# A change to a kernel

A Trainium2 kernel in raw Bass. Each change is traced through the code before it is run; then its result is given, and at the end why.

## The inputs

From the reference program:

~~~python
D_MODEL = 1024
BATCH = 1
SEQ = 2048
DEPTH = 1
MIX_WIDTH = D_MODEL
SSM_WIDTH = MIX_WIDTH // 2
CONV_WIDTH = MIX_WIDTH - SSM_WIDTH
SSM_GROUP = 16
SSM_N_GROUPS = SSM_WIDTH // SSM_GROUP
SSM_STATE = 64
CONV_HEAD_DIM = 64
CONV_N_HEADS = CONV_WIDTH // CONV_HEAD_DIM
CONV_K = 3
DT_MIN = 0.001
DT_MAX = 0.1
EPS = 1e-6
IN_COLS = 2 * SSM_WIDTH + 4 * CONV_WIDTH
GRID_W = 64
CTX_LEN = 256
D_MIX = D_MODEL
F_WIDTH = D_MIX // 4
N_FGROUPS = 4
FGROUP_DIM = F_WIDTH // N_FGROUPS
SSD_WIDTH = D_MIX - F_WIDTH
SSD_HEAD_DIM = 64
SSD_HEADS = SSD_WIDTH // SSD_HEAD_DIM
SSD_GROUPS = 4
HEADS_PER_GROUP = SSD_HEADS // SSD_GROUPS
D_STATE = 128
BC_WIDTH = SSD_GROUPS * D_STATE
CONV_DIM = SSD_WIDTH + 2 * BC_WIDTH
D_CONV = 7
CHUNK = 128
XBC_OFF = F_WIDTH + SSD_WIDTH
IN_WIDTH = XBC_OFF + CONV_DIM + 2 * SSD_HEADS
D_FF = -(-8 * D_MODEL // (3 * 256)) * 256
N_MOD = 6
_drawn_inputs = setup_inputs
def setup_inputs(seed=0):
    out = dict(first_inputs(seed))
    for name, value in second_inputs(seed + 1).items():
        if name != "x":
            out[name + "_2"] = value
    return out
def setup_inputs(seed=0):
    import zlib
    import numpy as np
    out = dict(_drawn_inputs(seed))
    spreads = {}
    factors = {'norm_gain': 2.893,
     'ssm_a_re': 64.0,
     'ssm_a_im': 41.312,
     'ssm_log_dt': 42.488,
     'ssm_b_re': 57.32,
     'ssm_b_im': 58.176,
     'ssm_c_re': 57.928,
     'ssm_c_im': 58.424,
     'ssm_d': 3.008,
     'b_glu': 187.088,
     'ctx_2': 43.432,
     'b_ada_2': 3.463,
     'conv_b_2': 8.0,
     'd_skip_2': 5.24,
     'c_ctx_2': 4.621}
    for name, (base, spread) in spreads.items():
        noise = np.random.default_rng([zlib.crc32(name.encode()), seed]).standard_normal(out[name].shape)
        drawn = base * np.exp(spread * noise) if base else spread * noise
        out[name] = __import__('jax').numpy.asarray(drawn.astype(out[name].dtype))
    for name, factor in factors.items():
        out[name] = (out[name] * factor).astype(out[name].dtype)
    return out
~~~

## The kernel

This version passes the check below. Parts that the changes do not touch are left out, as marked.

~~~python
from contextlib import ExitStack
import math
import numpy as np
# ... lines 4 to 9 stand in the diff
D = 1024
KD = D // P
L = 2048
LC = 256
LT = L + LC
TILES = L // P
NB = 512
LB = L // NB
EPS = 1e-6
# ... lines 19 to 23 left out
QP = G1 // 2
HALF = NC8 // P
SB = 16
NSB = NC8 // SB
# ... lines 28 to 30 left out
HEADS, HD, SG, ST = 12, 64, 4, 128
HR = HEADS // SG
CONV_DIM = SW + 2 * SG * ST
XT_ = CONV_DIM // P
KC = 7
ROWLEN = 64
XBC = FW + SW
NCH = L // P
CCH = LC // P
FF = 2816
FT = FF // P
class Mem:
    def __init__(self, nc, stage):
# ... lines 44 to 49 stand in the diff
        self.sems.append(self.nc.alloc_semaphore(f"{self.stage}_{name}"))
        return self.sems[-1]
    def block(self):
        return self.stack.enter_context(self.nc.Block())
    def __enter__(self):
        self.stack.__enter__()
        return self
    def __exit__(self, *e):
        self.stack.__exit__(*e)
# ... lines 59 to 61 left out
def over(ap, shape):
    return ap.broadcast_to(list(shape))
def columns(vec, tiles):
    return vec.rearrange("(k p) -> p k", p=P)
def every_partition(vec, n=P):
    return vec.partition_broadcast(n)
def make_constants(nc, ident, ones):
    with Mem(nc, "const") as m:
        zeroed, made = m.sem("zeroed"), m.sem("made")
        block = m.block()
        @block.gpsimd
        def _(pool):
            nc.gpsimd.memset(ident[:, :], 0.0).then_inc(zeroed, 1)
            nc.gpsimd.memset(ones[:, :], 1.0).then_inc(made, 1)
            pool.wait_ge(zeroed, 1)
            nc.gpsimd.affine_select(out=ident[:, :], in_=ident[:, :], compare_op=ALU.not_equal, fill=1.0,
                                    base=0, pattern=[[-1, P]], channel_multiplier=1).then_inc(made, 1)
            pool.wait_ge(made, 2)
def norm_to_columns(nc, stage, src, tiles, dst, col0, ident, gain, modulation=None):
    with Mem(nc, stage) as m:
        x = m.sb("x", P, 2, D)
        xn = m.sb("xn", P, 2, D)
        junk = m.sb("junk", P, D)
        stat = m.sb("stat", P, 2, 4)
# ... lines 86 to 88 left out
        eps = m.sb("eps", P, 1)
        ps = [m.ps(f"ps{i}", P, KD, P) for i in range(2)]
        vec = m.sem("vec")
        loaded = [m.sem(f"loaded{i}") for i in range(2)]
        squared, rooted, inverted, scaled = m.sem("squared"), m.sem("rooted"), m.sem("inverted"), m.sem("scaled")
        turned, placed, mul_done = m.sem("turned"), m.sem("placed"), m.sem("mul_done")
        ab, eps_set = m.sem("ab"), m.sem("eps_set")
        block = m.block()
# ... lines 97 to 121 left out
        def _(dve):
# ... lines 123 to 130 left out
            with dve.Fori(0, tiles // 2) as i:
                for j in range(2):
# ... lines 133 to 138 left out
                    to = dst[:, :, bass.ds(col0 + (2 * i + j) * P, P)]
# ... lines 140 to 146 left out
        def _(pe):
            with pe.Fori(0, tiles // 2) as i:
                for j in range(2):
                    pe.wait_ge(scaled, 2 * i + j + 3)
                    pe.wait_ge(placed, 2 * i + j + 1)
                    for k in range(KD):
                        t = nc.tensor.transpose(ps[j][:, k, :], xn[:, j, k * P:(k + 1) * P], ident[:, :])
                    t.then_inc(turned, 1)
def short_convolution(nc, xn, w_in, conv_w, out_t):
    with Mem(nc, "sc") as m:
# ... lines 157 to 164 left out
        loaded = [m.sem(f"loaded{i}") for i in range(2)]
        stored, free = m.sem("stored"), m.sem("free")
        proj, h_out, z_out, drained, step, whole = (m.sem(n) for n in ("proj", "h_out", "z_out", "drained", "step", "whole"))
        block = m.block()
        H, B, C, Z = range(4)
# ... lines 170 to 240 left out
        def _(pool):
            pool.sem_inc(free, 2)
            with pool.Fori(0, CW // P // 2) as i:
                for b in range(2):
                    pool.wait_ge(whole, 2 * i + b + 1)
                    pool.dma_start(out_t[bass.ds(SSM_W // P + 2 * i + b, 1), :, :].rearrange("k p l -> p (k l)"),
                                   y[:, b, :]).then_inc(stored, 16)
                    pool.wait_ge(stored, 16 * (2 * i + b) + 16)
                    pool.sem_inc(free, 1)
def silu_projection(nc, stage, xn, w, tiles, out_t):
    with Mem(nc, stage) as m:
        wt = m.sb("wt", P, 2, KD, P)
        sg = m.sb("sg", P, 2, NB)
        y = m.sb("y", P, 2, L)
        ps = [m.ps(f"ps{i}", P, NB) for i in range(2)]
        loaded = [m.sem(f"loaded{i}") for i in range(2)]
        stored, free = m.sem("stored"), m.sem("free")
        proj, gated, done = m.sem("proj"), m.sem("gated"), m.sem("done")
        block = m.block()
        wv = w.rearrange("(k p) c -> p k c", p=P)
        @block.sync
        def _(sp):
            with sp.Fori(0, tiles // 2) as i:
                for b in range(2):
                    sp.wait_ge(proj, (2 * i + b + 1) * LB)
                    sp.dma_start(wt[:, b, :, :], wv[:, :, bass.ds((2 * i + b) * P, P)]).then_inc(loaded[b], 16)
# ... lines 267 to 279 left out
        def _(act):
            nc.scalar.preload_act_table(ACT.Sigmoid)
            with act.Fori(0, tiles // 2) as i:
                for b in range(2):
                    for n in range(LB):
                        t = (2 * i + b) * LB + n
                        act.wait_ge(proj, t + 2 * LB + 1)
                        act.wait_ge(done, t + 1)
                        nc.scalar.activation(sg[:, n % 2, :], ps[n % 2][:, :], ACT.Sigmoid).then_inc(gated, 1)
        @block.vector
        def _(dve):
            dve.sem_inc(done, 2)
            with dve.Fori(0, tiles // 2) as i:
                for b in range(2):
                    dve.wait_ge(free, 2 * i + b + 1)
                    for n in range(LB):
                        dve.wait_ge(gated, (2 * i + b) * LB + n + 1)
                        nc.vector.tensor_tensor(y[:, b, n * NB:(n + 1) * NB], ps[n % 2][:, :], sg[:, n % 2, :], ALU.mult)\
                          .then_inc(done, 1)
        @block.gpsimd
        def _(pool):
            pool.sem_inc(free, 2)
            with pool.Fori(0, tiles // 2) as i:
                for b in range(2):
                    pool.wait_ge(done, (2 * i + b + 1) * LB + 2)
                    pool.dma_start(out_t[bass.ds(2 * i + b, 1), :, :].rearrange("k p l -> p (k l)"),
                                   y[:, b, :]).then_inc(stored, 16)
                    pool.wait_ge(stored, 16 * (2 * i + b) + 16)
                    pool.sem_inc(free, 1)
# ... lines 309 to 338 left out
        block = m.block()
# ... lines 340 to 366 left out
        def _(act):
            act.wait_ge(par, 96)
            nc.scalar.activation(sc[:, DT, :], dt[:, :], ACT.Exp).then_inc(act_done, 1)
            act.wait_ge(for_act, 1)
            nc.scalar.activation(sc[:, MAG, :], sc[:, X, :], ACT.Exp).then_inc(act_done, 1)
            act.wait_ge(for_act, 2)
            nc.scalar.activation(sc[:, SIN, :], sc[:, R, :], ACT.Sin).then_inc(act_done, 1)
            nc.scalar.activation(sc[:, COS, :], sc[:, N, :], ACT.Sin).then_inc(act_done, 1)
        @block.gpsimd
        def _(pool):
            nc.gpsimd.memset(kp[:, :, :], 0.0).then_inc(k_pad, 1)
# ... lines 378 to 525 left out
        loaded, cut, proj, kept, turned, placed = (m.sem(n) for n in ("loaded", "cut", "proj", "kept", "turned", "placed"))
        block = m.block()
        N = T8 // 2
        @block.sync
        def _(sp):
            sp.dma_start(w[:, :, :], w_u.rearrange("(k p) c -> p k c", p=P)).then_inc(loaded, 16)
# ... lines 532 to 584 left out
        made, kept, link, zero = (m.sem(n) for n in ("made", "kept", "link", "zero"))
        block = m.block()
        @block.tensor
        def _(pe):
            for r in range(QP):
                if r >= 4:
                    pe.wait_ge(kept, r - 3)
                for ri in range(2):
                    for g in range(2):
                        mm = nc.tensor.matmul(ps[r % 4][S1 * g:S1 * g + S1, ri, :], vw[:, ri, r, S1 * g:S1 * g + S1],
                                              uc[:, 2 * r + g, :], start=True, stop=True)
                mm.then_inc(made, 1)
        @block.scalar
        def _(act):
            for r in range(QP):
                act.wait_ge(made, r + 1)
                nc.scalar.activation(st[:, :, r, 1:NC8], ps[r % 4][:, :, 0:NC8 - 1], ACT.Copy).then_inc(kept, 1)
# ... lines 602 to 648 left out
        made, kept, turned, placed = (m.sem(n) for n in ("made", "kept", "turned", "placed"))
        block = m.block()
# ... lines 651 to 689 left out
        def _(dve):
            for half in range(HALF):
                to = yt[:, :, half * P * T8:(half + 1) * P * T8].rearrange("p t (c j) -> p t j c", j=T8)
                for j in range(T8):
                    dve.wait_ge(turned, half * T8 + j + 1)
                    nc.vector.tensor_copy(to[:, :, j, :], pst[j % 2][:, :, :]).then_inc(placed, 1)
def s5_gate(nc, yt, w_glu, b_glu, silu_z, out_t):
    KS = SSM_W // P
    with Mem(nc, "glu") as m:
        w = m.sb("w", P, KS, SSM_W)
        bias = m.sb("bias", P, KS)
        z = m.sb("z", P, 2, L)
        o = m.sb("o", P, 2, L)
        sg = m.sb("sg", P, 2, NB)
        ps = [m.ps(f"ps{i}", P, NB) for i in range(2)]
        loaded, biased = m.sem("loaded"), m.sem("biased")
        z_in = [m.sem(f"z_in{i}") for i in range(2)]
        stored = [m.sem(f"stored{i}") for i in range(2)]
        proj, gated, half_done, done = (m.sem(n) for n in ("proj", "gated", "half_done", "done"))
        block = m.block()
# ... lines 710 to 762 left out
        xr = m.sb("xr", P, 2, D)
        h = m.sb("h", P, 2, D)
        o = m.sb("o", P, 2, D)
        junk = m.sb("junk", P, D)
        stat = m.sb("stat", P, 2, 4)
        eps = m.sb("eps", P, 1)
        ps = [m.ps(f"ps{i}", P, D) for i in range(2)]
        w_in, eps_set = m.sem("w_in"), m.sem("eps_set")
        y_in = [m.sem(f"y_in{i}") for i in range(2)]
        x_in = [m.sem(f"x_in{i}") for i in range(2)]
        proj, added, squared, rooted, inverted, normed, stored, free = (
            m.sem(n) for n in ("proj", "added", "squared", "rooted", "inverted", "normed", "stored", "free"))
        block = m.block()
        rows_in = x.rearrange("(t p) d -> t p d", p=P)
        rows_out = x2.rearrange("(t p) d -> t p d", p=P)
# ... lines 778 to 839 left out
def modulations(nc, c, c_ctx, w_ada, b_ada, mod):
    NM = 6 * D
# ... lines 842 to 844 left out
        sg = m.sb("sg", P, KD, 2)
        row = m.sb("row", 2, NM)
        bias = m.sb("bias", 2, NM)
        ps = [m.ps(f"ps{i}", 2, NB) for i in range(2)]
        c_in, b_in, gated, ready = (m.sem(n) for n in ("c_in", "b_in", "gated", "ready"))
        loaded = [m.sem(f"loaded{i}") for i in range(2)]
        proj, added, stored = m.sem("proj"), m.sem("added"), m.sem("stored")
        block = m.block()
# ... lines 853 to 866 left out
        def _(act):
            act.wait_ge(c_in, 32)
            nc.scalar.activation(sg[:, :, :], cc[:, :, :], ACT.Sigmoid).then_inc(gated, 1)
# ... lines 870 to 895 left out
        bias = m.sb("bias", P, XT_)
        rows, half = L // ROWLEN, KC // 2
# ... lines 898 to 903 left out
        blocks = [(n * NB, NB) for n in range(LB)] + [(L, LC)]
        ps = [m.ps(f"ps{n}", P, NB) for n in range(len(blocks))]
        taps_in, padded = m.sem("taps_in"), m.sem("padded")
        loaded = [m.sem(f"loaded{i}") for i in range(2)]
        proj, kept, tap, silu, stored, free = (m.sem(n) for n in ("proj", "kept", "tap", "silu", "stored", "free"))
        block = m.block()
# ... lines 910 to 912 left out
        def _(sp):
            sp.dma_start(taps[:, :, :], conv_w.rearrange("(t p) k -> p t k", p=P)).then_inc(taps_in, 16)
            sp.dma_start(bias[:, :], columns(conv_b, XT_), allow_slow_non_contiguous=True).then_inc(taps_in, 16)
            with sp.Fori(0, XT_ // 2) as i:
                for b in range(2):
                    sp.wait_ge(proj, (2 * i + b + 1) * NBL)
                    sp.dma_start(wt[:, b, :, :], wv[:, :, bass.ds((2 * i + b) * P, P)]).then_inc(loaded[b], 16)
# ... lines 920 to 987 left out
def decays(nc, h_t, w_dt, dt_bias, a_log, decay_rows, totals, decay_cols, ident):
    R2 = 64
    CH = LT // P
    with Mem(nc, "dec") as m:
        w = m.sb("w", P, KD, R2)
        bias, al = m.sb("bias", R2, 1), m.sb("al", R2, 1)
# ... lines 994 to 996 left out
        cols = m.sb("cols", P, CH, 3, R2)
        blocks = [(n * NB, NB) for n in range(LB)] + [(L, LC)]
        ps = [m.ps(f"ps{n}", R2, NB) for n in range(len(blocks))]
        pst = [m.ps(f"pst{n}", P, 3, R2) for n in range(2)]
        zeroed, loaded, proj, kept, link, exped, ready, turned, placed, stored = (
            m.sem(n) for n in ("zeroed", "loaded", "proj", "kept", "link", "exped", "ready", "turned", "placed", "stored"))
        block = m.block()
# ... lines 1004 to 1027 left out
        def _(pool):
            nc.gpsimd.memset(w[:, :, :], 0.0).then_inc(zeroed, 1)
            nc.gpsimd.memset(bias[:, :], 0.0).then_inc(zeroed, 1)
            nc.gpsimd.memset(al[:, :], 0.0).then_inc(zeroed, 1)
# ... lines 1032 to 1046 left out
        def _(act):
            act.wait_ge(loaded, 96)
            nc.scalar.activation(al[:, :], al[:, :], ACT.Exp).then_inc(exped, 1)
            act.wait_ge(kept, 1)
            nc.scalar.activation(e[:, :], n_[:, :], ACT.Exp).then_inc(exped, 1)
            act.wait_ge(kept, 2)
            nc.scalar.activation(wgt[:, :], wgt[:, :], ACT.Exp).then_inc(exped, 1)
            nc.scalar.activation(etot[:, :], tot[:, :], ACT.Exp).then_inc(exped, 2)
# ... lines 1055 to 1106 left out
        mm = nc.tensor.matmul(pss[:, g // 2, (g % 2) * HR * HD:(g % 2 + 1) * HR * HD], rows[:, XR + g, :],
                              xw[:, g * HR:(g + 1) * HR, :].rearrange("p h d -> p (h d)"), start=True, stop=True)
# ... lines 1109 to 1121 left out
        loaded, turned, kept, weighted, made, link = (m.sem(n) for n in ("loaded", "turned", "kept", "weighted", "made", "link"))
        block = m.block()
        work = [(0, 0, hf, True), (0, 1, hb, True), (1, 0, hf, False), (1, 1, hb, False)]
        @block.sync
        def _(sp):
            for c in range(CCH):
                sp.dma_start(xc[:, c, :, :], xbc[0:TS, :, L + c * P:L + (c + 1) * P].rearrange("k p l -> p k l")).then_inc(loaded, 16)
                sp.dma_start(dc[:, c, :, :].rearrange("p a b -> p (a b)"), decay_cols[NCH + c, :, :]).then_inc(loaded, 16)
            sp.dma_start(dec[:, :, :].rearrange("p c h -> p (c h)"), every_partition(totals.rearrange("c h -> (c h)")))\
              .then_inc(loaded, 16)
# ... lines 1132 to 1142 left out
        def _(act):
            for c in range(CCH):
                act.wait_ge(turned, c + 1)
                if c:
                    act.wait_ge(made, 2 * c)
                nc.scalar.activation(rows[:, :, :], pst[:, 0:TS, :], ACT.Copy).then_inc(kept, 1)
# ... lines 1149 to 1185 left out
        start, turned, kept, weighted, made, decayed, ahead, stored, free, begun = (
            m.sem(n) for n in ("start", "turned", "kept", "weighted", "made", "decayed", "ahead", "stored", "free", "begun"))
        loaded = [m.sem(f"loaded{i}") for i in range(2)]
        block = m.block()
# ... lines 1190 to 1219 left out
        def _(act):
            act.sem_inc(kept, 2)
            with act.Fori(0, NCH // 2) as i:
                for b in range(2):
                    t = 2 * i + b
                    act.wait_ge(turned, t + 3)
                    act.wait_ge(made, t + 1)
                    nc.scalar.activation(rows[:, b, :, :], pst[b][:, 0:TS, :], ACT.Copy).then_inc(kept, 1)
# ... lines 1228 to 1270 left out
def ssd_outputs(nc, xbc, silu_z, decay_rows, totals, decay_cols, d_skip, hf, hb_in, y_t, ident, ones):
# ... lines 1272 to 1274 left out
    with Mem(nc, "so") as m:
# ... lines 1276 to 1286 left out
        cs = m.sb("cs", P, H2, P)
# ... lines 1288 to 1296 left out
        start, masks, begun = m.sem("start"), m.sem("masks"), m.sem("begun")
        loaded = [m.sem(f"loaded{i}") for i in range(2)]
        stored = [m.sem(f"stored{i}") for i in range(2)]
# ... lines 1300 to 1303 left out
        block = m.block()
        A, DT, W = 64, 0, 128
# ... lines 1306 to 1379 left out
        def _(dve):
# ... lines 1381 to 1390 left out
            with dve.Fori(0, NCH // 2) as i:
                for b in range(2):
# ... lines 1393 to 1425 left out
                    for k in range(XR):
                        last = nc.vector.scalar_tensor_tensor(out=y[:, b, k, :], in0=xc[:, b, k, :], scalar=skip[:, k:k + 1],
# ... lines 1428 to 1432 left out
        def _(pool):
# ... lines 1434 to 1440 left out
            with pool.Fori(0, NCH // 2) as i:
                for b in range(2):
# ... lines 1443 to 1446 left out
                    for x, hh, n in heads[HEADS:]:
                        last = nc.gpsimd.tensor_scalar(seg[:, n, :], decay[:, b, n, :], dc[:, b, A + 32 * x + hh:A + 32 * x + hh + 1],
# ... lines 1449 to 1469 left out
def fourier_mix(nc, h_t, w_u, over_b, over_c, over_a, y_t):
# ... lines 1471 to 1474 left out
    with Mem(nc, "fo") as m:
# ... lines 1476 to 1486 left out
        psg = [m.ps(f"psg{i}", P, FT2, 2 * P) for i in range(2)]
        psh = [m.ps(f"psh{i}", P, FT2, 2 * P) for i in range(2)]
        psy = [m.ps(f"psy{i}", P, FT2, P) for i in range(2)]
        (loaded, cut, proj, kept_u, made_g, kept_g, cut_g, made_h, kept_h, made_y, kept_y, stored) = (m.sem(n) for n in (
            "loaded", "cut", "proj", "kept_u", "made_g", "kept_g", "cut_g", "made_h", "kept_h", "made_y", "kept_y", "stored"))
        block = m.block()
# ... lines 1493 to 1520 left out
        def _(dve):
# ... lines 1522 to 1533 left out
            with dve.Fori(0, B // 2) as i:
                for b in range(2):
# ... lines 1536 to 1539 left out
                    to = y[:, :, :].rearrange("p t (k1 k2) -> p t k1 k2", k2=B)[:, :, :, bass.ds(t, 1)].rearrange("p t a b -> p t (a b)")
# ... lines 1541 to 1576 left out
def output_rows_2(nc, y_t, w_out, g_ssd, g_post, gate, x2, x3, ones):
    KF = FW // P
    KS = SW // P
    with Mem(nc, "or2") as m:
        w = m.sb("w", P, KD, D)
        gs = m.sb("gs", P, KS)
        gg = m.sb("gg", P, 2, D)
        y = m.sb("y", P, 2, KD, P)
        sq = m.sb("sq", P, 2, KS, P)
        xr = m.sb("xr", P, 2, D)
        h = m.sb("h", P, 2, D)
        o = m.sb("o", P, 2, D)
        junk = m.sb("junk", P, D)
        stat = m.sb("stat", P, 2, 8)
        eps = m.sb("eps", P, 1)
# ... lines 1592 to 1594 left out
        w_in, eps_set, scaled_w = m.sem("w_in"), m.sem("eps_set"), m.sem("scaled_w")
        y_in = [m.sem(f"y_in{i}") for i in range(2)]
        x_in = [m.sem(f"x_in{i}") for i in range(2)]
        (squared_y, summed, root_y, f_out, proj_f, proj, inv, mixed, squared, rooted, normed, added, stored, free) = (
            m.sem(n) for n in ("squared_y", "summed", "root_y", "f_out", "proj_f", "proj", "inv", "mixed", "squared", "rooted",
                               "normed", "added", "stored", "free"))
        block = m.block()
        rows_in = x2.rearrange("(t p) d -> t p d", p=P)
        rows_out = x3.rearrange("(t p) d -> t p d", p=P)
# ... lines 1604 to 1642 left out
        def _(act):
# ... lines 1644 to 1646 left out
            with act.Fori(0, TILES // 2) as i:
                for b in range(2):
# ... lines 1649 to 1659 left out
                    nc.scalar.activation(stat[:, b, 3:4], stat[:, b, 2:3], ACT.Sqrt, scale=1.0 / D, bias=eps[:, :]).then_inc(rooted, 1)
        @block.vector
        def _(dve):
            nc.vector.memset(eps[:, :], EPS).then_inc(eps_set, 1)
# ... lines 1664 to 1666 left out
            nc.vector.tensor_tensor(gg[:, 0, :], gg[:, 0, :], gg[:, 1, :], ALU.mult).then_inc(scaled_w, 1)
            dve.wait_ge(scaled_w, KS + 1)
            dve.sem_inc(mixed, 2)
            dve.sem_inc(added, 2)
            with dve.Fori(0, TILES // 2) as i:
                for b in range(2):
                    t = 2 * i + b
                    dve.wait_ge(root_y, t + 1)
                    nc.vector.reciprocal(stat[:, b, 1:2], stat[:, b, 0:1]).then_inc(inv, 1)
                    dve.wait_ge(inv, 2 * t + 1)
                    dve.wait_ge(proj, t + 3)
                    dve.wait_ge(f_out, t + 2)
                    nc.vector.scalar_tensor_tensor(out=h[:, b, :], in0=pss[b][:, :], scalar=stat[:, b, 1:2], in1=h[:, b, :],
                                                   op0=ALU.mult, op1=ALU.add).then_inc(mixed, 1)
                    dve.wait_ge(rooted, t + 1)
                    nc.vector.reciprocal(stat[:, b, 4:5], stat[:, b, 3:4]).then_inc(inv, 1)
                    dve.wait_ge(inv, 2 * t + 2)
                    dve.wait_ge(free, t + 1)
                    nc.vector.scalar_tensor_tensor(out=o[:, b, :], in0=h[:, b, :], scalar=stat[:, b, 4:5], in1=gg[:, 0, :],
                                                   op0=ALU.mult, op1=ALU.mult).then_inc(normed, 1)
                    dve.wait_ge(normed, t + 1)
                    dve.wait_ge(x_in[b], 16 * i + 16)
                    nc.vector.tensor_tensor(o[:, b, :], o[:, b, :], xr[:, b, :], ALU.add).then_inc(added, 1)
        @block.gpsimd
        def _(pool):
            pool.sem_inc(free, 2)
            with pool.Fori(0, TILES // 2) as i:
                for b in range(2):
                    t = 2 * i + b
                    pool.wait_ge(added, t + 3)
# ... lines 1697 to 1827 stand in the diff
        make_constants(nc, ident, ones)
        modulations(nc, d["c_2"][0], d["c_ctx_2"], d["w_ada_2"][0], d["b_ada_2"][0], d["s_mod"])
        w_in = d["w_in"][0]
        with Mem(nc, "m1") as m1:
            uc = m1.sb("uc", P, G1, NC8)
            with Mem(nc, "m1a") as m2:
                xn = m2.sb("xn", P, KD, L)
                norm_to_columns(nc, "n1", d["x"][0], TILES, xn, 0, ident, d["norm_gain"][0])
                silu_projection(nc, "z1", xn, w_in[:, SSM_W:2 * SSM_W], SSM_W // P, d["s_z1"])
# ... lines 1837 to 1850 left out
        mod, modc = (lambda i: d["s_mod"][0, i * D:(i + 1) * D]), (lambda i: d["s_mod"][1, i * D:(i + 1) * D])
        with Mem(nc, "m3") as m3:
# ... lines 1853 to 1856 left out
            convolved_projection(nc, ht, w_in2[:, XBC:XBC + CONV_DIM], d["conv_w_2"][0], d["conv_b_2"][0], d["s_xbc"])
            decays(nc, ht, w_in2[:, XBC + CONV_DIM:], d["dt_bias_2"][0], d["a_log_2"][0], d["s_decay_rows"],
                   d["s_totals"], d["s_decay_cols"], ident)
            fourier_mix(nc, ht, w_in2[:, 0:FW], d["t_over_b"], d["t_over_c"], d["t_over_a"], d["s_y2"])
        with Mem(nc, "m4") as m4:
            hf, hb = m4.sb("hf", P, HEADS, HD), m4.sb("hb", P, HEADS, HD)
            context_states(nc, d["s_xbc"], d["s_totals"], d["s_decay_cols"], hf[:, :, :], hb[:, :, :], ident)
            backward_states(nc, d["s_xbc"], d["s_totals"], d["s_decay_cols"], hb, d["s_hb"], ident)
# ... lines 1865 to 1875 stand in the diff
    "s_z2": (SW // P, P, L), "s_xbc": (XT_, P, LT), "s_decay_rows": (LT // P, 2 * HEADS, P), "s_totals": (LT // P, 2 * HEADS),
    "s_decay_cols": (LT // P, P, 3 * 64), "s_hb": (NCH, P, HEADS * HD), "s_y2": (KD, P, L), "s_x3": (L, D),
}
_INS = ["x", "norm_gain", "w_in", "ssm_a_re", "ssm_a_im", "ssm_log_dt", "ssm_b_re", "ssm_b_im", "ssm_c_re", "ssm_c_im",
        "ssm_d", "w_glu", "b_glu", "conv_w", "w_out", "final_norm_gain", "c_2", "ctx_2", "c_ctx_2", "w_ada_2", "b_ada_2",
        "g_pre_mix_2", "g_post_mix_2", "g_pre_ffn_2", "g_post_ffn_2", "w_in_2", "conv_w_2", "conv_b_2", "dt_bias_2",
        "a_log_2", "d_skip_2", "g_ssd_2", "w_out_2", "w_gate_2", "w_up_2", "w_down_2"]
def kernel(**inputs):
# ... lines 1884 to 1892 left out
    for name, shape in SCRATCH.items():
# ... lines 1894 to 1898 left out
~~~

## The check

Each version is built for the chip and then run in the instruction-level simulator with its race detector on. The run must end, and the outputs must be finite and agree with the reference within bounds. A version can fail by a data race, a semaphore race, a deadlock, NaN or inf, wrong values, a read of memory that it has not written, or a refusal by the build. The simulator fills memory that was never written with NaN and refuses most reads of bytes that still belong to an earlier tile.

## Change 1, to the kernel above

~~~diff
--- before.py
+++ after.py
@@ -4,6 +4,7 @@
 import concourse.bass as bass
 from concourse import mybir
 F32 = mybir.dt.float32
+F32R = mybir.dt.float32r
 ALU = mybir.AluOpType
 ACT = mybir.ActivationFunctionType
 P = 128
@@ -44,6 +45,8 @@
         self.nc, self.stage, self.stack, self.sems = nc, stage, ExitStack(), []
     def sb(self, name, *shape):
         return self.stack.enter_context(self.nc.sbuf_tensor(f"{self.stage}_{name}", list(shape), F32))
+    def sb_r(self, name, *shape):
+        return self.stack.enter_context(self.nc.sbuf_tensor(f"{self.stage}_{name}", list(shape), F32R))
     def ps(self, name, *shape):
         return self.stack.enter_context(self.nc.psum_tensor(f"{self.stage}_{name}", list(shape), F32))
     def sem(self, name):
@@ -1697,131 +1700,331 @@
                     pool.dma_start(rows_out[bass.ds(t, 1), :, :].rearrange("t p d -> p (t d)"), o[:, b, :]).then_inc(stored, 16)
                     pool.wait_ge(stored, 16 * t + 16)
                     pool.sem_inc(free, 1)
-def feed_forward(nc, h_t, w_gate, w_up, w_down, g_post, gate, x3, out):
+def feed_forward(nc, x3, g_pre, shift, scale, w_gate, w_up, w_down, g_post, gate, out, ident):
     RT = NB // P
     DH = D // 2
+    NF = 2 * FT
+    PIECES = 4
     with Mem(nc, "ff") as m:
-        wg = m.sb("wg", P, 2, 2, KD, P)
-        wd = m.sb("wd", P, 4, DH)
+        hraw = m.sb("hraw", P, KD, P)
+        hb_lo, hb_hi = m.sb_r("hb_lo", P, KD, NB), m.sb_r("hb_hi", P, KD, NB)
+        wg = m.sb("wg", P, 2, KD, P)
+        wg_lo, wg_hi = m.sb_r("wg_lo", P, 2, 2, KD, P), m.sb_r("wg_hi", P, 2, 2, KD, P)
+        wd = m.sb("wd", P, PIECES, DH)
+        wd_lo, wd_hi = m.sb_r("wd_lo", P, PIECES, DH), m.sb_r("wd_hi", P, PIECES, DH)
+        a_lo = m.sb_r("a_lo", P, PIECES, NB)
+        a_hi = m.sb_r("a_hi", P, PIECES, NB)
         act_t = m.sb("act", P, FT, NB)
         sg = m.sb("sg", P, 2, NB)
-        gg = m.sb("gg", P, 2, D)
-        xr = m.sb("xr", P, RT, D)
+        gg = m.sb("gg", P, D)
+        xt = m.sb("xt", P, 2, D)
+        xr = m.sb("xr", P, 2, D)
         h = m.sb("h", P, RT, D)
-        stat = m.sb("stat", P, RT, 4)
-        junk = m.sb("junk", P, D)
+        ncol = m.sb("ncol", P, 3, KD)
+        nstat = m.sb("nstat", P, 2, 4)
+        stat = m.sb("stat", P, RT, 5)
         eps = m.sb("eps", P, 1)
         psg = [m.ps(f"psg{i}", P, 2, NB) for i in range(2)]
         psd = [m.ps(f"psd{i}", P, NB) for i in range(RT)]
-        start, eps_set = m.sem("start"), m.sem("eps_set")
+        start, ready = m.sem("start"), m.sem("ready")
         loaded = [m.sem(f"loaded{i}") for i in range(2)]
-        d_in = [m.sem(f"d_in{i}") for i in range(4)]
-        (proj, gated, act_free, made, used, down, kept, squared, rooted, inv, normed, added, x_in, stored) = (m.sem(n) for n in (
-            "proj", "gated", "act_free", "made", "used", "down", "kept", "squared", "rooted", "inv", "normed", "added", "x_in", "stored"))
+        d_in = [m.sem(f"d_in{i}") for i in range(PIECES)]
+        xt_in = [m.sem(f"xt_in{i}") for i in range(2)]
+        (w_hi, w_lo, proj, gated, made, p_hi, p_lo, used, kept, squared, summed, rooted, inv, normed, added, stored) = (
+            m.sem(n) for n in ("w_hi", "w_lo", "proj", "gated", "made", "p_hi", "p_lo", "used", "kept", "squared", "summed",
+                               "rooted", "inv", "normed", "added", "stored"))
+        x_in = [m.sem(f"x_in{i}") for i in range(2)]
+        (n_sq, n_root, n_inv, n_scaled, n_turned, n_placed, n_shift, n_hi, n_lo) = (
+            m.sem(n) for n in ("n_sq", "n_root", "n_inv", "n_scaled", "n_turned", "n_placed", "n_shift", "n_hi", "n_lo"))
+        h_free, begun = m.sem("h_free"), m.sem("begun")
         block = m.block()
         gv, uv = (w.rearrange("(k p) c -> p k c", p=P) for w in (w_gate, w_up))
         dv = w_down.rearrange("(f p) d -> f p d", p=P)
         rows_in = x3.rearrange("(t p) d -> p t d", p=P)
         rows_out = out.rearrange("(t p) d -> p t d", p=P)
-        NF = 2 * FT
+        LOAD_AT = (0, 0, 10, 16)
+        SCALE_AT = (4, 8, 14, 20)
+        TURN_AT = (8, 13, 19, 25)
+        PLACE_AT = (9, 14, 20, 26)
+        WEIGHTS_AT = (10, 33)
+        SPLIT_AT = (26, 38)
+        DEPTH_ = 3
+        def blocks(eng, body):
+            with eng.Fori(0, LB - 1) as n:
+                body(n, False)
+            body(LB - 1, True)
+        def piece(j):
+            return j // FT, j % FT, j % PIECES
         @block.sync
         def _(sp):
-            sp.dma_start(gg[:, 0, :], every_partition(g_post)).then_inc(start, 16)
-            sp.dma_start(gg[:, 1, :], every_partition(gate)).then_inc(start, 16)
-            with sp.Fori(0, LB) as n:
-                with sp.Fori(0, FT // 2) as i:
+            sp.dma_start(gg[:, :], every_partition(g_post)).then_inc(start, 16)
+            sp.dma_start(sg[:, :, :].rearrange("p a b -> p (a b)"), every_partition(gate)).then_inc(start, 16)
+            for i, v in enumerate((g_pre, shift, scale)):
+                sp.dma_start(ncol[:, i, :], columns(v, KD), allow_slow_non_contiguous=True).then_inc(start, 16)
+            def load_rows(n, r):
+                sp.wait_ge(n_turned, n * RT + r + 1)
+                sp.dma_start(xt[:, r % 2, :], rows_in[:, bass.ds(n * RT + r, 1), :].rearrange("p t d -> p (t d)"))\
+                  .then_inc(xt_in[r % 2], 16)
+            def load_tile(n, t, b):
+                for x, v in enumerate((gv, uv)):
+                    sp.wait_ge(w_lo, n * (2 * FT) + 2 * t + x + 1)
+                    sp.dma_start(wg[:, x, :, :], v[:, :, bass.ds(t * P, P)]).then_inc(loaded[x], 16)
+            def load_piece(n, j):
+                half, f, s = piece(j)
+                sp.wait_ge(p_lo, n * (2 * NF) + 2 * j + 1)
+                sp.dma_start(wd[:, s, :], dv[f, :, half * DH:(half + 1) * DH]).then_inc(d_in[s], 16)
+            def body(n, last):
+                with sp.Fori(0, FT // 2 - 1) as i:
                     for b in range(2):
-                        t = n * FT + 2 * i + b
-                        sp.wait_ge(proj, t + 1)
-                        for x, v in enumerate((gv, uv)):
-                            sp.dma_start(wg[:, b, x, :, :], v[:, :, bass.ds((2 * i + b) * P, P)]).then_inc(loaded[b], 16)
-                for half in range(2):
-                    for f in range(FT):
-                        s = (half * FT + f) % 4
-                        sp.wait_ge(used, n * NF + half * FT + f + 1)
-                        sp.dma_start(wd[:, s, :], dv[f, :, half * DH:(half + 1) * DH]).then_inc(d_in[s], 16)
+                        load_tile(n, 2 * i + b + 2, b)
+                for j in range(NF):
+                    load_piece(n, j)
+                    if not last:
+                        for r in range(RT):
+                            if LOAD_AT[r] == j:
+                                load_rows(n + 1, r)
+                        for b in range(2):
+                            if WEIGHTS_AT[b] == j:
+                                load_tile(n + 1, b, b)
+            load_rows(0, 0)
+            load_rows(0, 1)
+            load_tile(0, 0, 0)
+            load_tile(0, 1, 1)
+            load_rows(0, 2)
+            load_rows(0, 3)
+            blocks(sp, body)
         @block.tensor
         def _(pe):
             pe.sem_inc(proj, 2)
             pe.sem_inc(used, 4)
-            with pe.Fori(0, LB) as n:
+            pe.sem_inc(n_turned, 2)
+            def turn(n, r):
+                pe.wait_ge(n_scaled, n * RT + r + 1)
+                pe.wait_ge(n_placed, n * RT + r + 1)
+                for k in range(KD):
+                    x, c = k // 4, (k % 4) * P
+                    t = nc.tensor.transpose(psg[r % 2][:, x, c:c + P], xt[:, r % 2, k * P:(k + 1) * P], ident[:, :])
+                t.then_inc(n_turned, 1)
+            def three(to, left, right, first, last):
+                for p, (x, y) in enumerate(((0, 0), (0, 1), (1, 0))):
+                    mm = nc.tensor.matmul(to, left[x], right[y], start=(first and p == 0), stop=(last and p == 2))
+                return mm
+            def body(n, last):
+                pe.wait_ge(n_lo, (n + 1) * RT + 1)
+                pe.wait_ge(n_placed, (n + 1) * RT + 2)
+                pe.sem_inc(begun, 1)
                 with pe.Fori(0, FT // 2) as i:
                     for b in range(2):
                         t = n * FT + 2 * i + b
-                        pe.wait_ge(loaded[b], (n * (FT // 2) + i) * 32 + 32)
+                        pe.wait_ge(w_lo, n * (2 * FT) + 4 * i + 2 * b + 4)
                         pe.wait_ge(made, t + 1)
                         for x in range(2):
                             for k in range(KD):
-                                mm = nc.tensor.matmul(psg[b][:, x, :], wg[:, b, x, k, :], h_t[:, k, bass.ds(n * NB, NB)],
-                                                      start=(k == 0), stop=(k == KD - 1))
+                                mm = three(psg[b][:, x, :], (wg_hi[:, b, x, k, :], wg_lo[:, b, x, k, :]),
+                                           (hb_hi[:, k, :], hb_lo[:, k, :]), k == 0, k == KD - 1)
                         mm.then_inc(proj, 1)
                 pe.wait_ge(made, n * FT + FT + 2)
-                for half in range(2):
-                    pe.wait_ge(kept, 2 * n + half + 1)
-                    for f in range(FT):
-                        s = (half * FT + f) % 4
-                        pe.wait_ge(d_in[s], n * (NF // 4 * 16) + 16 * ((half * FT + f) // 4) + 16)
+                for j in range(NF):
+                    half, f, s = piece(j)
+                    if f == 0:
+                        pe.wait_ge(kept, 2 * n + half + 1)
+                    pe.wait_ge(p_lo, n * (2 * NF) + 2 * j + 2 + 2 * PIECES)
+                    for r in range(RT):
+                        rs = slice(r * P, (r + 1) * P)
+                        mm = three(psd[r][:, :], (a_hi[:, s, rs], a_lo[:, s, rs]),
+                                   (wd_hi[:, s, :], wd_lo[:, s, :]), f == 0, f == FT - 1)
+                    mm.then_inc(used, 1)
+                    if not last:
                         for r in range(RT):
-                            mm = nc.tensor.matmul(psd[r][:, :], act_t[:, f, r * P:(r + 1) * P], wd[:, s, :],
-                                                  start=(f == 0), stop=(f == FT - 1))
-                        mm.then_inc(used, 1)
+                            if TURN_AT[r] == j:
+                                turn(n + 1, r)
+            for r in range(RT):
+                turn(0, r)
+            blocks(pe, body)
         @block.scalar
         def _(act):
-            act.wait_ge(eps_set, 1)
+            act.wait_ge(ready, 3)
             act.sem_inc(kept, 1)
-            with act.Fori(0, LB) as n:
+            def root(n, r):
+                act.wait_ge(xt_in[r % 2], n * (RT // 2 * 16) + 16 * (r // 2) + 16)
+                nc.scalar.activation(sg[:, :, :].rearrange("p a b -> p (a b)"), xt[:, r % 2, :], ACT.Square, accum_out=nstat[:, r % 2, 0:1]).then_inc(n_sq, 1)
+                act.wait_ge(n_sq, n * RT + r + 1)
+                nc.scalar.activation(nstat[:, r % 2, 1:2], nstat[:, r % 2, 0:1], ACT.Sqrt, scale=1.0 / D, bias=eps[:, :])\
+                  .then_inc(n_root, 1)
+            def tile_hi(n, i, b):
+                t = n * FT + 2 * i + b
+                act.wait_ge(proj, t + 1)
+                for x in range(2):
+                    act.wait_ge(loaded[x], 16 * t + 16)
+                    nc.scalar.activation(wg_hi[:, b, x, :, :], wg[:, x, :, :], ACT.Copy).then_inc(w_hi, 1)
+            def piece_hi(n, j):
+                half, f, s = piece(j)
+                act.wait_ge(used, n * NF + j + 1)
+                act.wait_ge(d_in[s], n * (NF // PIECES * 16) + 16 * (j // PIECES) + 16)
+                nc.scalar.activation(wd_hi[:, s, :], wd[:, s, :], ACT.Copy).then_inc(p_hi, 1)
+                nc.scalar.activation(a_hi[:, s, :], act_t[:, f, :], ACT.Copy).then_inc(p_hi, 1)
+            def body(n, last):
                 nc.scalar.preload_act_table(ACT.Silu)
-                with act.Fori(0, FT // 2) as i:
+                def silu(i, b):
+                    t = n * FT + 2 * i + b
+                    act.wait_ge(proj, t + 3)
+                    act.wait_ge(made, t + 1)
+                    nc.scalar.activation(sg[:, b, :], psg[b][:, 0, :], ACT.Silu).then_inc(gated, 1)
+                with act.Fori(0, FT // 2 - 1) as i:
                     for b in range(2):
-                        t = n * FT + 2 * i + b
-                        act.wait_ge(proj, t + 3)
-                        act.wait_ge(made, t + 1)
-                        nc.scalar.activation(sg[:, b, :], psg[b][:, 0, :], ACT.Silu).then_inc(gated, 1)
-                for half in range(2):
-                    act.wait_ge(used, n * NF + (half + 1) * FT + 4)
-                    if half == 0:
-                        act.wait_ge(added, n + 1)
-                    for r in range(RT):
-                        last = nc.scalar.activation(h[:, r, half * DH:(half + 1) * DH], psd[r][:, :], ACT.Copy)
-                    last.then_inc(kept, 1)
-                act.wait_ge(kept, 2 * n + 3)
-                for r in range(RT):
-                    nc.scalar.activation(junk[:, :], h[:, r, :], ACT.Square, accum_out=stat[:, r, 0:1]).then_inc(squared, 1)
-                    act.wait_ge(squared, n * RT + r + 1)
-                nc.scalar.activation(stat[:, :, 1:2], stat[:, :, 0:1], ACT.Sqrt, scale=1.0 / D, bias=eps[:, :]).then_inc(rooted, 1)
-                act.wait_ge(stored, 16 * n + 16)
-                act.dma_start(xr[:, :, :], rows_in[:, bass.ds(n * RT, RT), :]).then_inc(x_in, 16)
-                act.wait_ge(added, n + 2)
-                act.dma_start(rows_out[:, bass.ds(n * RT, RT), :], xr[:, :, :]).then_inc(stored, 16)
-            act.wait_ge(stored, 16 * LB + 16)
+                        silu(i, b)
+                        tile_hi(n, i + 1, b)
+                for b in range(2):
+                    silu(FT // 2 - 1, b)
+                act.wait_ge(made, n * FT + FT + 2)
+                for j in range(DEPTH_):
+                    piece_hi(n, j)
+                for j in range(NF):
+                    if j + DEPTH_ < NF:
+                        piece_hi(n, j + DEPTH_)
+                    if not last:
+                        for r in range(RT):
+                            if SCALE_AT[r] == j:
+                                root(n + 1, r)
+                        for b in range(2):
+                            if SPLIT_AT[b] == j:
+                                tile_hi(n + 1, 0, b)
+                    if j % FT == FT - 1:
+                        half = j // FT
+                        act.wait_ge(used, n * NF + (half + 1) * FT + 4)
+                        if half == 0:
+                            act.wait_ge(h_free, n + 1)
+                        cols = slice(half * DH, (half + 1) * DH)
+                        for r in range(RT):
+                            to = nc.scalar.activation(h[:, r, cols], psd[r][:, :], ACT.Copy)
+                        to.then_inc(kept, 1)
+                        act.wait_ge(kept, 2 * n + half + 2)
+                        for r in range(RT):
+                            nc.scalar.activation(sg[:, 0, :], h[:, r, cols], ACT.Square, accum_out=stat[:, r, half:half + 1])\
+                              .then_inc(squared, 1)
+                            act.wait_ge(squared, n * (2 * RT) + half * RT + r + 1)
+                act.wait_ge(summed, n + 1)
+                nc.scalar.activation(stat[:, :, 3:4], stat[:, :, 2:3], ACT.Sqrt, scale=1.0 / D, bias=eps[:, :]).then_inc(rooted, 1)
+            for r in range(RT):
+                root(0, r)
+            tile_hi(0, 0, 0)
+            tile_hi(0, 0, 1)
+            blocks(act, body)
         @block.vector
         def _(dve):
-            nc.vector.memset(eps[:, :], EPS).then_inc(eps_set, 1)
-            dve.wait_ge(start, 32)
-            nc.vector.tensor_tensor(gg[:, 0, :], gg[:, 0, :], gg[:, 1, :], ALU.mult).then_inc(eps_set, 1)
-            dve.wait_ge(eps_set, 2)
+            nc.vector.memset(eps[:, :], EPS).then_inc(ready, 1)
+            dve.wait_ge(start, 80)
+            nc.vector.tensor_tensor(gg[:, :], gg[:, :], sg[:, :, :].rearrange("p a b -> p (a b)"), ALU.mult).then_inc(ready, 1)
+            nc.vector.scalar_tensor_tensor(out=ncol[:, 0, :], in0=ncol[:, 2, :], scalar=1.0, in1=ncol[:, 0, :],
+                                           op0=ALU.add, op1=ALU.mult).then_inc(ready, 1)
+            dve.wait_ge(ready, 3)
             dve.sem_inc(made, 2)
-            dve.sem_inc(added, 1)
-            dve.sem_inc(stored, 16)
-            with dve.Fori(0, LB) as n:
-                dve.wait_ge(used, n * NF + 4)
-                dve.sem_inc(act_free, 1)
-                with dve.Fori(0, FT // 2) as i:
+            dve.sem_inc(n_placed, 2)
+            dve.sem_inc(h_free, 1)
+            dve.sem_inc(n_lo, 1)
+            dve.sem_inc(w_lo, 2)
+            dve.sem_inc(p_lo, 2 * PIECES)
+            def scaled_rows(n, r):
+                dve.wait_ge(n_root, n * RT + r + 1)
+                nc.vector.reciprocal(nstat[:, r % 2, 2:3], nstat[:, r % 2, 1:2]).then_inc(n_inv, 1)
+                dve.wait_ge(n_inv, n * RT + r + 1)
+                nc.vector.tensor_scalar(xt[:, r % 2, :], xt[:, r % 2, :], nstat[:, r % 2, 2:3], None, ALU.mult).then_inc(n_scaled, 1)
+            def place(n, r):
+                dve.wait_ge(n_turned, n * RT + r + 3)
+                dve.wait_ge(n_lo, n * RT + r + 1)
+                nc.vector.tensor_tensor(hraw[:, :, :],
+                                        psg[r % 2][:, :, :].rearrange("p x (k l) -> p (x k) l", l=P),
+                                        over(ncol[:, 0, :, None], (P, KD, P)), ALU.mult).then_inc(n_placed, 1)
+            def tile_lo(n, t, b):
+                for x in range(2):
+                    dve.wait_ge(w_hi, n * (2 * FT) + 2 * t + x + 1)
+                    nc.vector.tensor_tensor(wg_lo[:, b, x, :, :], wg[:, x, :, :], wg_hi[:, b, x, :, :].bitcast(F32),
+                                            ALU.subtract).then_inc(w_lo, 1)
+            def piece_lo(n, j):
+                half, f, s = piece(j)
+                dve.wait_ge(p_hi, n * (2 * NF) + 2 * j + 2)
+                nc.vector.tensor_tensor(wd_lo[:, s, :], wd[:, s, :], wd_hi[:, s, :].bitcast(F32), ALU.subtract)\
+                  .then_inc(p_lo, 1)
+                nc.vector.tensor_tensor(a_lo[:, s, :], act_t[:, f, :], a_hi[:, s, :].bitcast(F32), ALU.subtract).then_inc(p_lo, 1)
+            def body(n, last):
+                def multiply(t, b):
+                    dve.wait_ge(gated, n * FT + t + 1)
+                    nc.vector.tensor_tensor(act_t[:, bass.ds(t, 1), :].rearrange("p f l -> p (f l)"),
+                                            psg[b][:, 1, :], sg[:, b, :], ALU.mult).then_inc(made, 1)
+                with dve.Fori(0, FT // 2 - 1) as i:
                     for b in range(2):
-                        t = n * FT + 2 * i + b
-                        dve.wait_ge(gated, t + 1)
-                        nc.vector.tensor_tensor(act_t[:, bass.ds(2 * i + b, 1), :].rearrange("p f l -> p (f l)"),
-                                                psg[b][:, 1, :], sg[:, b, :], ALU.mult).then_inc(made, 1)
+                        multiply(2 * i + b, b)
+                        tile_lo(n, 2 * i + b + 2, b)
+                for b in range(2):
+                    multiply(FT - 2 + b, b)
+                dve.wait_ge(made, n * FT + FT + 2)
+                for j in range(DEPTH_):
+                    piece_lo(n, j)
+                for j in range(NF):
+                    if j + DEPTH_ < NF:
+                        piece_lo(n, j + DEPTH_)
+                    if not last:
+                        for r in range(RT):
+                            if SCALE_AT[r] == j:
+                                scaled_rows(n + 1, r)
+                            if PLACE_AT[r] == j:
+                                place(n + 1, r)
+                        for b in range(2):
+                            if SPLIT_AT[b] == j:
+                                tile_lo(n + 1, b, b)
+                dve.wait_ge(squared, (n + 1) * (2 * RT))
+                nc.vector.tensor_tensor(stat[:, :, 2:3], stat[:, :, 0:1], stat[:, :, 1:2], ALU.add).then_inc(summed, 1)
                 dve.wait_ge(rooted, n + 1)
-                nc.vector.reciprocal(stat[:, :, 2:3], stat[:, :, 1:2]).then_inc(inv, 1)
+                nc.vector.reciprocal(stat[:, :, 4:5], stat[:, :, 3:4]).then_inc(inv, 1)
                 dve.wait_ge(inv, n + 1)
                 for r in range(RT):
-                    last = nc.vector.scalar_tensor_tensor(out=h[:, r, :], in0=h[:, r, :], scalar=stat[:, r, 2:3], in1=gg[:, 0, :],
-                                                          op0=ALU.mult, op1=ALU.mult)
-                last.then_inc(normed, 1)
-                dve.wait_ge(normed, n + 1)
-                dve.wait_ge(x_in, 16 * n + 16)
-                nc.vector.tensor_tensor(xr[:, :, :], h[:, :, :], xr[:, :, :], ALU.add).then_inc(added, 1)
+                    nc.vector.scalar_tensor_tensor(out=h[:, r, :], in0=h[:, r, :], scalar=stat[:, r, 4:5], in1=gg[:, :],
+                                                   op0=ALU.mult, op1=ALU.mult).then_inc(normed, 1)
+            for r in range(RT):
+                scaled_rows(0, r)
+                place(0, r)
+            tile_lo(0, 0, 0)
+            tile_lo(0, 1, 1)
+            blocks(dve, body)
+        @block.gpsimd
+        def _(pool):
+            pool.wait_ge(start, 80)
+            def shift_and_split(n, r):
+                cs = slice(r * P, (r + 1) * P)
+                pool.wait_ge(n_placed, n * RT + r + 3)
+                nc.gpsimd.tensor_tensor(hraw[:, :, :], hraw[:, :, :], over(ncol[:, 1, :, None], (P, KD, P)), ALU.add)\
+                  .then_inc(n_shift, 1)
+                pool.wait_ge(n_shift, n * RT + r + 1)
+                pool.sem_inc(begun, 1)
+                nc.gpsimd.tensor_copy(hb_hi[:, :, cs], hraw[:, :, :]).then_inc(n_hi, 1)
+                pool.wait_ge(n_hi, n * RT + r + 1)
+                nc.gpsimd.tensor_tensor(hb_lo[:, :, cs], hraw[:, :, :], hb_hi[:, :, cs].bitcast(F32), ALU.subtract)\
+                    .then_inc(n_lo, 1)
+            def load_residual(n, r):
+                pool.dma_start(xr[:, r % 2, :], rows_in[:, bass.ds(n * RT + r, 1), :].rearrange("p t d -> p (t d)"))\
+                    .then_inc(x_in[r % 2], 16)
+            def body(n, last):
+                load_residual(n, 0)
+                load_residual(n, 1)
+                if not last:
+                    for r in range(RT):
+                        shift_and_split(n + 1, r)
+                for r in range(RT):
+                    t = n * RT + r
+                    pool.wait_ge(x_in[r % 2], n * (RT // 2 * 16) + 16 * (r // 2) + 16)
+                    pool.wait_ge(normed, t + 1)
+                    pool.sem_inc(begun, 1)
+                    nc.gpsimd.tensor_tensor(h[:, r, :], h[:, r, :], xr[:, r % 2, :], ALU.add).then_inc(added, 1)
+                    pool.wait_ge(added, t + 1)
+                    pool.sem_inc(begun, 1)
+                    pool.dma_start(rows_out[:, bass.ds(t, 1), :].rearrange("p t d -> p (t d)"), h[:, r, :]).then_inc(stored, 16)
+                    if r + 2 < RT:
+                        load_residual(n, r + 2)
+                pool.wait_ge(stored, n * (16 * RT) + 16 * RT)
+                pool.sem_inc(h_free, 1)
+            for r in range(RT):
+                shift_and_split(0, r)
+            blocks(pool, body)
 def program(nc, d):
     with Mem(nc, "all") as m:
         ident, ones = m.sb("ident", P, P), m.sb("ones", P, P)
@@ -1865,11 +2068,8 @@
             ssd_outputs(nc, d["s_xbc"], d["s_z2"], d["s_decay_rows"], d["s_totals"], d["s_decay_cols"], d["d_skip_2"][0],
                         hf, d["s_hb"], d["s_y2"], ident, ones)
         output_rows_2(nc, d["s_y2"], d["w_out_2"][0], d["g_ssd_2"][0], d["g_post_mix_2"][0], mod(2), d["s_x2"], d["s_x3"], ones)
-        with Mem(nc, "m5") as m5:
-            h2 = m5.sb("h2", P, KD, L)
-            norm_to_columns(nc, "n3", d["s_x3"], TILES, h2, 0, ident, d["g_pre_ffn_2"][0], (mod(3), mod(4)))
-            feed_forward(nc, h2, d["w_gate_2"][0], d["w_up_2"][0], d["w_down_2"][0], d["g_post_ffn_2"][0], mod(5), d["s_x3"],
-                         d["out"][0])
+        feed_forward(nc, d["s_x3"], d["g_pre_ffn_2"][0], mod(3), mod(4), d["w_gate_2"][0], d["w_up_2"][0], d["w_down_2"][0],
+                     d["g_post_ffn_2"][0], mod(5), d["out"][0], ident)
 SCRATCH = {
     "s_mod": (2, 6 * D),
     "s_z1": (SSM_W // P, P, L), "s_y1": (KD, P, L), "s_kernels": (H1, G1, 7 * H1 + P), "s_x2": (L, D),
~~~

### Trace

1. Hunks in order.
   - `F32R` is added beside `F32`.
   - `sb_r` is added, allocating SBUF tensors typed F32R.
   - `feed_forward` is rewritten. It takes x3 and the norm vectors and norms the rows itself (xt, nstat, hraw, hb_lo/hb_hi). It splits weights (wg to wg_lo/wg_hi, wd to wd_lo/wd_hi) and activations (a_lo/a_hi), and runs three matmuls per product. PSUM is psg (2 x 2 banks) and psd (4 banks). There are 39 semaphores, five engine programs, a `Fori(0, LB - 1)` and a peeled last block.
   - `program` drops the m5 block with `norm_to_columns` "n3" and calls the new function with ident.

2. Space. Per partition:
   - hraw 4096, hb pair 32768, wg 8192, wg pair 32768, wd 8192, wd pair 16384, a pair 16384;
   - act 45056, sg 4096, gg 4096, xt 8192, xr 8192, h 16384, small ones 212;
   - with ident and ones at 1024, the total is 206036.

   The Trainium skill's SBUF page gives about 208 KiB usable, so it fits with about 6,800 bytes spare. PSUM is 4 + 4 = 8 banks, which fits exactly.

3. Operands. Are the F32R tiles written before use, and by legal engines? hb_hi and hb_lo are written by GpSimd from hraw in SBUF, with no PSUM operand. wg_hi, wd_hi and a_hi come from ScalarE; the lo halves come from VectorE. Each matmul gets F32R on both sides and at most 512 output columns, one bank. `place` has psg as its only PSUM tensor input; ncol is in SBUF. Nothing visible is illegal. Whether the builder has a further F32R rule, the Trainium skill does not say.

4. Constants. Five `start` DMAs give 80, and `dve.wait_ge(start, 80)` and `pool.wait_ge(start, 80)` match. `ready` gets 3 (eps, gg, ncol), and ScalarE waits for 3 before root writes sg, which held the gate. This closes the sg overwrite.

5. Weight ring in steady state. wg has one slot per x. `sp.wait_ge(w_lo, n * (2 * FT) + 2 * t + x + 1)` with `dve.sem_inc(w_lo, 2)`: for tile t the value needed is 2 + 44n + 2(t-1) + x + 1, so the wait means that tile t-1 has been split for this x. Tile 0 needs 1 and 2, which the initial 2 supplies. Tile 1, x = 0, needs 3, and that third count can only come from `tile_lo(0, 0, 0)`. Who reaches that line, and when?

6. First trip on the sync queue, in order:
   - `load_rows(0, 0)`: n_turned >= 1, from the initial 2, passes.
   - `load_rows(0, 1)`: n_turned >= 2, passes.
   - `load_tile(0, 0, 0)`: w_lo >= 1 and >= 2, passes.
   - `load_tile(0, 1, 1)`: w_lo >= 3, waits.
   - `load_rows(0, 2)` and `load_rows(0, 3)` come only after that wait.

7. First trip on VectorE. After the sem_incs the prologue is
   `for r in range(RT): scaled_rows(0, r); place(0, r)`
   and only then `tile_lo(0, 0, 0)`. Rows 0 and 1 go through: n_root 1 and 2, then place with n_turned >= 3 and >= 4 from PE's first two turns, and n_lo >= 1 and >= 2 from the initial 1 and the Pool split of row 0. At r = 2, `dve.wait_ge(n_root, n * RT + r + 1)` needs n_root >= 3.

8. First trip on ScalarE. `for r in range(RT): root(0, r)` stands before `tile_hi(0, 0, 0)`. Root at r = 2 waits `xt_in[0] >= 0 + 16 * 1 + 16 = 32`. Only `load_rows(0, 0)` has added 16 there; the next 16 comes from `load_rows(0, 2)`, which sync has not issued.

9. The cycle: sync waits for w_lo = 3; w_lo = 3 needs VectorE past row 3; VectorE at row 2 needs n_root = 3; ScalarE at row 2 needs xt_in[0] = 32; that needs the sync queue past w_lo = 3. Can another increment break it? w_lo is incremented only by `dve.sem_inc(w_lo, 2)` and in `tile_lo`; xt_in[0] only in `load_rows` with even r. Besides, `tile_lo` needs w_hi from `tile_hi`, itself behind root(0, 3) on ScalarE. PE stops at turn(0, 2), waiting n_scaled >= 3, and Pool at row 2, waiting n_placed >= 5. Neither touches the two counts. No schedule avoids it, because every wait sits in program order on its own queue.

10. Remaining places, briefly. Piece ring: the wd reload waits p_lo >= 88n + 2j + 1, which with the initial 8 is the wd_lo of piece j-4; right. `used >= 44n + j + 1` with the initial 4 is PE finished with piece j-4; right. PE's `p_lo >= 88n + 2j + 10` is both halves of piece j; right. psd: kept >= 2n + half + 1 with the initial 1 is the previous evacuation; right.

11. Does the same inversion occur between blocks? With n+1, load_rows 2 at j = 10 waits for turn 0 at PE's j = 8. In the j = 10 trip `load_tile(n + 1, 0, 0)` needs w_lo 44(n+1)+1 and +2, already there. The second tile is loaded at j = 33, after the split at j = 26, with all four row loads issued by j = 16. The steady order is consistent; only the prologue places the second tile ahead of rows 2 and 3.

12. Could a race be met before the stall? Up to row 1, hraw passes from place to Pool under n_placed and back under n_lo; psg[0] and psg[1] are separate banks under n_turned and n_placed; sg Square writes are separated by `act.wait_ge(n_sq, ...)`. These close. `wg` tile 0 is loaded and not yet read.

13. Weighing: one fault is certain on every schedule, the prologue cycle of steps 6 to 9; no earlier fault shows in the printed lines. A builder refusal over F32R is a small remaining possibility. The forecast is a hang at the start of `feed_forward`, with sync held at w_lo >= 3, ScalarE at xt_in[0] >= 32 and VectorE at n_root >= 3.

Verdict before the run: it deadlocks (chance of passing: 3 in 100).

### Result

The version deadlocked.

~~~text
DeadlockException: Deadlock detected!
simulate(): machine quiescent with 14 timeline(s) still parked — deadlock:
  Core 0: DVE waits for ACT, ACT waits for SP, SP waits for DVE.
  The program has branches, so an instruction said to be still to come may never run.
  Core 0: DVE is stuck at I-10154 (Reciprocal, kernel.py:1929): ff_n_root (Sem129) is 2 and must be >= 3. ACT I-9360 (Activation, kernel.py:1852) would add 1, but comes 1 instruction after I-9358, where ACT is stuck; 5 more instructions would add to it.
  Core 0: ACT is stuck at I-9358 (Activation, kernel.py:1850): ff_xt_in0 (Sem108) is 16 and must be >= 32. SP I-7321 (DMACopy, kernel.py:1766) would add 16, but comes 2 instru
~~~

## Trying a fix

Steps 6 to 9 found this fault. SP is held at `load_tile(0, 1, 1)`, leaving `ff_xt_in0` at 16 where ACT needs 32; hence `ff_n_root` stays 2 and DVE cannot reach 3. Rows 2 and 3 must be queued before tile 1. The message is cut after the SP entry.

~~~diff
--- before.py
+++ after.py
@@ -1790,7 +1790,7 @@
             load_rows(0, 1)
             load_tile(0, 0, 0)
-            load_tile(0, 1, 1)
             load_rows(0, 2)
             load_rows(0, 3)
+            load_tile(0, 1, 1)
             blocks(sp, body)
         @block.tensor
~~~

Row 2 now waits only for turn 0 and row 3 for turn 1, neither of which needs a weight tile. All four roots can then finish, tile 0 is split, and w_lo reaches 3 for tile 1. No count or space total changes. The steady order places row loads before the second tile already. What stays open is a fault never yet reached: a race in the block body, or wrong values from the F32R splitting. Chance of passing: 85 in 100.

The patched version passed the check.

The run confirms that the reordered prologue gets through and that the later blocks, which the first run never reached, pass with it; the patched version was not run on a chip. The printed message breaks off inside the clause about the SP copy, not after it, so it shows no line for SP's own wait. It gives only that SP waits for DVE, and the wait on `w_lo` comes from the code. The patch cures the fault with no wait weakened. It gives up only having tile 1's load queued ahead of rows 2 and 3. Splitting tile 0 before VectorE's later rows would need the same move on ScalarE too.

## Why change 1 failed

The deciding rule comes from the code: each queue meets its waits in program order, and no other increment reaches these counts. Before the change, `pe.sem_inc(proj, 2)` paid for both slots of `wg`, and rows were normed in a separate stage. A chip would hang too (not run); the Trainium skill's page on debugging hangs lists an unsatisfiable set of semaphore waits as a cause.

The trace in hindsight. The forecast was right. Steps 6 to 9 decided it and hold in the code: the sync order, the two starved waits, and the claim that `w_lo` has no other increment.

The 206036 bytes, the 39 semaphores and the ring counts of step 10 agree with a recount. The result settles step 3's doubt about a build refusal: this version was built and simulated. Step 11's finding that only the prologue is inverted fits the pass of the patched version, which moves one line. No second fault showed in that run.

To carry over. When a change adds a prologue that primes several rings from one queue, trace that queue's first waits against the other engines' prologue order. A load must not wait for a slot release that comes only after work fed by later loads on the same queue.
